# A change to a kernel

A Trainium2 kernel in Tile. Each change is traced through the code before it is run; then its result is given, and at the end why.

## The inputs

From the reference program:

~~~python
D_MODEL = 1024
BATCH = 1
SEQ = 512
DEPTH = 2
MEM_TOKENS = 256
N_BRANCH = 4
BRANCH_DIM = 512
CONV_DIM = 512
CONV_WIDTH = 3
DSA_HEADS = 8
DSA_HEAD_DIM = 64
IDX_HEADS = 8
IDX_DIM = 64
TOPK_MAX = 256
Q_BLOCK = 128
HG_HEADS = 4
HG_DK = 128
HG_DV = 128
HG_CHUNK = 64
MEM_HEADS = 4
MEM_HEAD_DIM = 128
ROPE_THETA = 500000.0
ROT_DIM = DSA_HEAD_DIM // 4
FFN_DIM = ((8 * D_MODEL // 3 + 255) // 256) * 256
EPS = 1e-6
SPLIT_SIZES = (CONV_DIM, CONV_DIM, CONV_DIM,
               DSA_HEADS * DSA_HEAD_DIM, DSA_HEAD_DIM, DSA_HEAD_DIM,
               IDX_HEADS * IDX_DIM, IDX_DIM, IDX_HEADS,
               HG_HEADS * HG_DK, HG_HEADS * HG_DK, HG_HEADS * HG_DV, HG_HEADS * HG_DV,
               MEM_HEADS * MEM_HEAD_DIM,
               N_BRANCH * D_MODEL)
IN_COLS = sum(SPLIT_SIZES)
kernel_name = 'hybrid_gated_conv_dsa_hgrn2_mem'
_drawn_inputs = setup_inputs
def setup_inputs(seed: int = 0) -> dict:
    key = jax.random.key(seed)
    ks = jax.random.split(key, 20)
    f32 = jnp.float32
    def nrm(k, shape, scale):
        return jax.random.normal(k, shape, f32) * scale
    def gain(k, shape):
        return 1.0 + 0.02 * jax.random.normal(k, shape, f32)
    return {
        'x': nrm(ks[0], (BATCH, SEQ, D_MODEL), 1.0),
        'mem': nrm(ks[1], (BATCH, MEM_TOKENS, D_MODEL), 1.0),
        'positions': jnp.broadcast_to(jnp.arange(SEQ, dtype=jnp.int32), (BATCH, SEQ)),
        'norm_mix': gain(ks[2], (DEPTH, D_MODEL)),
        'w_in': nrm(ks[3], (DEPTH, D_MODEL, IN_COLS), D_MODEL ** -0.5),
        'conv_w': nrm(ks[4], (DEPTH, CONV_WIDTH, CONV_DIM), CONV_WIDTH ** -0.5),
        'dsa_q_norm': gain(ks[5], (DEPTH, DSA_HEAD_DIM)),
        'dsa_k_norm': gain(ks[6], (DEPTH, DSA_HEAD_DIM)),
        'hgrn_lower_bounds': nrm(ks[7], (DEPTH, HG_HEADS * HG_DK), 0.5),
        'hgrn_out_norm': gain(ks[8], (DEPTH, HG_DV)),
        'mem_norm': gain(ks[9], (D_MODEL,)),
        'mem_w_kv': nrm(ks[10], (DEPTH, D_MODEL, 2 * MEM_HEADS * MEM_HEAD_DIM), D_MODEL ** -0.5),
        'mem_q_norm': gain(ks[11], (DEPTH, MEM_HEAD_DIM)),
        'mem_k_norm': gain(ks[12], (DEPTH, MEM_HEAD_DIM)),
        'w_lift': nrm(ks[13], (DEPTH, N_BRANCH, BRANCH_DIM, D_MODEL), BRANCH_DIM ** -0.5),
        'w_out': nrm(ks[14], (DEPTH, D_MODEL, D_MODEL), D_MODEL ** -0.5),
        'norm_ffn': gain(ks[15], (DEPTH, D_MODEL)),
        'ffn_w_up': nrm(ks[16], (DEPTH, D_MODEL, 2 * FFN_DIM), D_MODEL ** -0.5),
        'ffn_w_down': nrm(ks[17], (DEPTH, FFN_DIM, D_MODEL), FFN_DIM ** -0.5),
    }
def setup_inputs(seed=0):
    import zlib
    import numpy as np
    out = dict(_drawn_inputs(seed))
    spreads = {}
    factors = {'dsa_q_norm': 8.0,
     'dsa_k_norm': 8.0,
     'hgrn_lower_bounds': 4.192,
     'hgrn_out_norm': 5.98,
     'mem_norm': 8.0,
     'mem_q_norm': 8.0,
     'mem_k_norm': 8.0,
     'norm_ffn': 2.704}
    for name, (base, spread) in spreads.items():
        noise = np.random.default_rng([zlib.crc32(name.encode()), seed]).standard_normal(out[name].shape)
        drawn = base * np.exp(spread * noise) if base else spread * noise
        out[name] = __import__('jax').numpy.asarray(drawn.astype(out[name].dtype))
    for name, factor in factors.items():
        out[name] = (out[name] * factor).astype(out[name].dtype)
    return out
~~~

## The kernel

This version passes the check below. Parts that the changes do not touch are left out, as marked.

~~~python
import math
from contextlib import ExitStack
from itertools import chain
import numpy as np
import concourse.bass as bass
import concourse.tile as tile
from concourse import mybir
from concourse.masks import make_identity
from concourse._compat import with_exitstack
F32 = mybir.dt.float32
F32R = mybir.dt.float32r
I32 = mybir.dt.int32
U8 = mybir.dt.uint8
AF = mybir.ActivationFunctionType
OP = mybir.AluOpType
AX = mybir.AxisListType
PSUM = bass.MemoryType.PSUM
P = 128
S = 512
NT = S // P
D = 1024
KD = D // P
DEPTH = 2
MEM = 256
HD = 64
ROT = 16
TOPK = 128
CH = 64
NCH = S // CH
FF = 2816
EPS = 1e-6
ROPE_THETA = 500000.0
C_AX, C_AB, C_AC, C_DQ, C_DK, C_IQ, C_IK = 0, 512, 1024, 1536, 2048, 2176, 2688
C_GQ, C_GF, C_GI, C_GG, C_MQ, C_GATE = 2760, 3272, 3784, 4296, 4808, 5320
REPL = -3.0e38
NONC = -2.0e38
OFF = -1.0e30
AHEAD = 3000
EARLY = ["mmbcmmbmmbsccsmmcsssmsccbmb", "mmbmmbmmcbsccsmmcsssmsccbmb"]
MM_BUFS = 3
TR_BUFS = 3
AT_BUFS = 2
HB = 2
HG = ["zzzHHlHlHzzzHHHHll", "zzzHHHHllzzzHHHllH"]
WARM = 14
LOOK = ["0000", "0010"]
W_BUFS, RAW_BUFS, G_BUFS, PT_BUFS, PR_BUFS = 3, 2, 4, 2, 5
MV_BUFS, MP_BUFS = 1, 3
R1, R2 = 6, 3
def pieces(value, bits, count):
    out, rest = [], value
    for _ in range(count):
        e = math.floor(math.log2(rest))
        q = 2.0 ** (e - bits + 1)
        c = math.floor(rest / q) * q
        out.append(c)
        rest -= c
    return out + [float(np.float32(rest))]
@with_exitstack
def hybrid_trunk(ctx: ExitStack, tc: tile.TileContext, x, mem, positions, norm_mix, w_in, conv_w,
                 dsa_q_norm, dsa_k_norm, hgrn_lower_bounds, hgrn_out_norm, mem_norm, mem_w_kv,
                 mem_q_norm, mem_k_norm, w_lift, w_out, norm_ffn, ffn_w_up, ffn_w_down, out):
    nc = tc.nc
    act, dve, pe, pool = nc.scalar, nc.vector, nc.tensor, nc.gpsimd
    consts = ctx.enter_context(tc.tile_pool(name="consts", bufs=1))
    start = ctx.enter_context(ExitStack())
    state = ctx.enter_context(tc.tile_pool(name="state", bufs=1))
    wpool = ctx.enter_context(tc.tile_pool(name="weights", bufs=2))
    pmm = ctx.enter_context(tc.tile_pool(name="pmm", bufs=MM_BUFS, space=PSUM))
    pat = ctx.enter_context(tc.tile_pool(name="pat", bufs=2, space=PSUM))
    sp = start.enter_context(tc.tile_pool(name="start", bufs=1))
    order = mybir.DependencyInfo(mybir.DependencyClass.NoSync, mybir.DependencyReason.DATA)
    tables = {AF.Exp: "natural_log_exp_and_others", AF.Ln: "natural_log_exp_and_others",
              AF.Silu: "silu_and_others"}
    table = {"set": None, "load": None, "users": []}
    def A(dst, src, func, **kw):
        name = tables.get(func)
        if name is not None and name != table["set"]:
            load = act.preload_act_table_set(name)
            for u in table["users"]:
                tc.add_manual_dep(load.ins, u.name, order, reason="table set")
            table.update(set=name, load=load.ins, users=[])
        i = act.activation(dst, src, func, **kw)
        if name is not None:
            tc.add_manual_dep(i.ins, table["load"].name, order, reason="table set")
            table["users"].append(i.ins)
        return i
    def mm_ps():
        return pmm.tile([P, 512], F32, name="mm")
    def at_ps():
        return pat.tile([P, 512], F32, name="at", bufs=AT_BUFS)
    def tr_ps():
        return pat.tile([P, 512], F32, name="tr", bufs=TR_BUFS)
    def f(ap):
        return ap.bitcast(F32)
    ident = consts.tile([P, P], F32, name="ident")
    make_identity(nc, ident)
    ones_d = consts.tile([P, P], F32, name="ones_d")
    dve.memset(ones_d, 1.0 / D)
    ones_h = consts.tile([P, P], F32, name="ones_h")
    dve.memset(ones_h, 1.0 / P)
    eps = consts.tile([P, 1], F32, name="eps")
    dve.memset(eps, EPS)
    half = consts.tile([P, 1], F32, name="half")
    dve.memset(half, -math.log(2.0))
    one = consts.tile([P, 1], F32, name="one")
    dve.memset(one, 1.0)
    neg = consts.tile([P, P], F32, name="neg")
    dve.memset(neg, NONC)
    causal_bias = consts.tile([P, P], F32, name="causal_bias")
# ... lines 111 to 113 left out
    future = consts.tile([P, P], U8, name="future")
    dve.tensor_scalar(future, causal_bias, 0.0, None, op0=OP.is_lt)
    tri_f = sp.tile([P, P], F32, name="tri_f")
# ... lines 117 to 119 left out
    tri = consts.tile([P, P], U8, name="tri")
    dve.tensor_copy(tri, tri_f)
    ps = tr_ps()
    for _ in range(WARM):
        pe.matmul(ps[:, :P], ones_d, ones_d, start=True, stop=True)
    rows = sp.tile([P, P], F32, name="rows")
    n_rows = 78
    warm = consts.tile([P, 1], F32, name="warm")
    A(warm, one, AF.Exp)
    mem_in = sp.tile([P, 2, D], F32, name="mem_in")
    nc.sync.dma_start(mem_in, mem[0].rearrange("(t p) d -> p t d", p=P))
    for lo, src in ((0, norm_mix.rearrange("l (c p) -> (l c) p", p=P)),
                    (16, norm_ffn.rearrange("l (c p) -> (l c) p", p=P)),
                    (32, mem_norm.rearrange("(c p) -> c p", p=P)),
                    (40, conv_w.rearrange("l w (c p) -> (l w c) p", p=P)),
                    (64, hgrn_lower_bounds.rearrange("l (c p) -> (l c) p", p=P)),
                    (72, hgrn_out_norm), (74, mem_q_norm), (76, mem_k_norm)):
        (nc.scalar if lo < 40 else nc.sync).dma_start(rows[lo:lo + src.shape[0], :], src)
    prm = consts.tile([P, n_rows], F32, name="prm")
    ps = tr_ps()
    pe.transpose(ps[:, :n_rows], rows[:n_rows, :], ident[:n_rows, :n_rows])
    A(prm, ps[:, :n_rows], AF.Copy)
    def g_mix(l, c):
        return prm[:, l * KD + c:l * KD + c + 1]
    def g_ffn(l, c):
        return prm[:, 16 + l * KD + c:16 + l * KD + c + 1]
    def g_mem(c):
        return prm[:, 32 + c:33 + c]
    def g_conv(l, w, c):
        i = 40 + (l * 3 + w) * 4 + c
        return prm[:, i:i + 1]
    def col(i):
        return prm[:, i:i + 1]
    gq_b, gk_b = [], []
    for l in range(DEPTH):
        a = sp.tile([P, HD], F32, name=f"gq_raw{l}")
        nc.gpsimd.dma_start(a, bass.AP(tensor=dsa_q_norm.tensor, offset=dsa_q_norm.offset + l * HD,
                                       ap=[[0, P], [1, HD]]))
        g = consts.tile([P, HD], F32, name=f"gq{l}")
        dve.tensor_scalar(g, a, HD ** -0.5, None, op0=OP.mult)
        gq_b.append(g)
        b = consts.tile([P, HD], F32, name=f"gk{l}")
        nc.gpsimd.dma_start(b, bass.AP(tensor=dsa_k_norm.tensor, offset=dsa_k_norm.offset + l * HD,
                                       ap=[[0, P], [1, HD]]))
        gk_b.append(b)
    def rstd(dst, ms, y, a):
        A(y, ms, AF.Ln, bias=eps[:, 0:1])
        A(y, y, AF.Exp, scale=-0.5, bias=half[:, 0:1])
        A(a, y, AF.Square, scale=2.0)
        dve.scalar_tensor_tensor(a, ms, EPS, a, op0=OP.add, op1=OP.mult)
        dve.scalar_tensor_tensor(dst, a, 3.0, y, op0=OP.subtract, op1=OP.mult, reverse0=True)
    def rstd_into(dst, ms, scratch, n):
        rstd(dst, ms, scratch(n), scratch(n))
    def small(n, name="small", bufs=12):
        return consts.tile([P, 8], F32, name=name, bufs=bufs)[:, :n]
    def sigmoid(dst, z, e):
        A(e, z, AF.Abs)
        A(e, e, AF.Exp, scale=-1.0)
        A(e, e, AF.Ln, bias=one[:, 0:1])
        dve.scalar_tensor_tensor(e, z, 0.0, e, op0=OP.min, op1=OP.subtract)
        A(dst, e, AF.Exp)
    class Chunk:
        def __init__(self, src, kt, n):
            self.kt, self.step = kt, min(kt, 1024 // n)
            raw = wpool.tile([P, 2048], F32, name="w_raw", bufs=RAW_BUFS)[:, :kt * n].rearrange("p (k n) -> p k n", n=n)
            nc.sync.dma_start(raw, src.rearrange("(k p) n -> p k n", p=P))
            self.parts = []
            for k in range(0, kt, self.step):
                e = min(kt, k + self.step)
                m = (e - k) * n
                hi, lo = (wpool.tile([P, 1024], F32R, name=nm, bufs=W_BUFS)[:, :m].rearrange("p (k n) -> p k n", n=n)
                          for nm in ("w_hi", "w_lo"))
                with tc.high_priority(offset=AHEAD):
                    A(hi, raw[:, k:e], AF.Copy)
                    dve.tensor_sub(lo, raw[:, k:e], f(hi))
                self.parts.append((range(k, e), hi, lo))
        def at(self, k):
            hi, lo = self.parts[k // self.step][1:]
            return hi[:, k % self.step, :], lo[:, k % self.step, :]
        def tile(self, k, j):
            hi, lo = self.at(k)
            return hi[:, j * P:(j + 1) * P], lo[:, j * P:(j + 1) * P]
    def wchunk(src, kt, n):
        return Chunk(src, kt, n)
    def pair(a, k, s=slice(None)):
        return a[0][:, k, s], a[1][:, k, s]
    def features(w, a, js, k0=0, kt=None, pss=None):
        kt = w.kt if kt is None else kt
        pss = [mm_ps() for _ in js] if pss is None else pss
        for ks, _, _ in w.parts:
            for j, ps in zip(js, pss):
                for k in ks:
                    mm3(ps, w.tile(k, j), pair(a, k0 + k), k0 + k == 0, k0 + k == kt - 1)
        return pss
    def tokens(w, a, t, ps, k0=0, kt=None):
        kt = w.kt if kt is None else kt
        for k in range(k0, k0 + w.kt):
            mm3(ps, pair(a, k, slice(t * P, (t + 1) * P)), w.at(k - k0), k == 0, k == kt - 1)
    def tokens_wide(ws, a, kt, pss):
        k0 = 0
        for w in ws:
            for ks, _, _ in w.parts:
                for t, ps in enumerate(pss):
                    for k in ks:
                        mm3(ps, pair(a, k0 + k, slice(t * P, (t + 1) * P)), w.at(k), k0 + k == 0, k0 + k == kt - 1)
            k0 += w.kt
    def mm3(ps, a, b, first, last):
        ah, al = a
        bh, bl = b
        pe.matmul(ps, ah, bh, start=first, stop=False)
        pe.matmul(ps, ah, bl, start=False, stop=False)
        pe.matmul(ps, al, bh, start=False, stop=last)
    x_dram = nc.dram_tensor("x_spill", [P, KD, S], F32, kind="Internal").ap()
    kv_dram = [nc.dram_tensor(f"kv{l}", [P, 4, 2, 2, MEM], F32, kind="Internal").ap() for l in range(DEPTH)]
    def new_h():
        return (state.tile([P, KD, S], F32R, name="h_hi", bufs=1),
                state.tile([P, KD, S], F32R, name="h_lo", bufs=1))
    def h_chunk(h, ssq, c, gain, xs):
        A(h[0][:, c, :], xs, AF.Copy, scale=gain)
        dve.scalar_tensor_tensor(h[1][:, c, :], xs, gain, f(h[0][:, c, :]), op0=OP.mult, op1=OP.subtract)
        if ssq is None:
            return
        if c == 0:
            A(ssq, xs, AF.Square)
        else:
            sq = state.tile([P, S], F32, name="sq", bufs=2)
            A(sq, xs, AF.Square)
            dve.tensor_add(ssq, ssq, sq)
    def new_ssq():
        return state.tile([P, S], F32, name="ssq", bufs=1)
    def scratch512(n):
        return state.tile([P, S], F32, name="sq", bufs=2)[:, :n]
    def column_means(ps, ones, sq, hi, lo):
        A(hi, sq, AF.Copy)
        dve.tensor_sub(lo, sq, f(hi))
        pe.matmul(ps, ones, hi, start=True, stop=False)
        pe.matmul(ps, ones, lo, start=False, stop=True)
    def norm_feature(ssq):
        ps = tr_ps()
        column_means(ps, ones_dr, ssq, *(scratch512(S).bitcast(F32R) for _ in range(2)))
        r = state.tile([P, S], F32, name="rstd", bufs=1)
        rstd(r, ps, scratch512(S), scratch512(S))
        return r
    def norm_token(ssq):
        ps = tr_ps()
        for t in range(NT):
            pe.matmul(ps[:, t:t + 1], ssq[:, t * P:(t + 1) * P], ones_d[:, 0:1], start=True, stop=True)
        r = small(NT, name="rstd_t", bufs=2)
        rstd_into(r, ps[:, :NT], small, NT)
        return r
    def steps(*gens):
        gens = list(gens)
        while gens:
            for g in list(gens):
                if next(g, gens) is gens:
                    gens.remove(g)
    cos2 = consts.tile([P, NT, ROT], F32, name="cos2")
    sin2 = consts.tile([P, NT, ROT], F32, name="sin2")
    pos_i = sp.tile([NT, P], I32, name="pos_i")
    nc.gpsimd.dma_start(pos_i, positions.rearrange("b (c p) -> (b c) p", p=P))
    def rope_tables():
        rp = sp
        pos_f = rp.tile([NT, P], F32, name="pos_f")
        dve.tensor_copy(pos_f, pos_i)
        ps = tr_ps()
        pe.transpose(ps[:, :NT], pos_f, ident[:NT, :NT])
        pos = rp.tile([P, NT], F32, name="pos")
        dve.tensor_copy(pos, ps[:, :NT])
        r = rp.tile([P, NT, ROT // 2], F32, name="r")
        ex = np.arange(0, ROT, 2, dtype=np.float32) / np.float32(ROT)
        freq = np.float32(1.0) / np.power(np.float32(ROPE_THETA), ex, dtype=np.float32)
        for j in range(ROT // 2):
            dve.tensor_scalar(r[:, :, j], pos, float(freq[j]), None, op0=OP.mult)
        r = r.rearrange("p a b -> p (a b)")
        def tt(name):
            return rp.tile([P, NT * ROT // 2], F32, name=name)
        def nearest(dst, src, scale):
            dve.tensor_scalar(dst, src, scale, None, op0=OP.mult)
            dve.tensor_scalar(dst, dst, 1.5 * 2.0 ** 23, None, op0=OP.add)
            dve.tensor_scalar(dst, dst, -1.5 * 2.0 ** 23, None, op0=OP.add)
        n, q, qa, y2, sn, cs, t1 = (tt(f"rope{i}") for i in range(7))
        for period, bits, count in ((2 * math.pi * 4096, 7, 5), (math.pi / 2, 9, 3)):
            nearest(n, r, 1.0 / period)
            for c in pieces(period, bits, count):
                dve.scalar_tensor_tensor(r, n, -c, r, op0=OP.mult, op1=OP.add)
        nearest(q, n, 0.25)
        dve.scalar_tensor_tensor(q, q, -4.0, n, op0=OP.mult, op1=OP.add)
        dve.scalar_tensor_tensor(qa, q, -1.0, q, op0=OP.mult, op1=OP.max)
        dve.tensor_mul(y2, r, r)
        for dst, top in ((sn, 9), (cs, 10)):
            dve.tensor_scalar(dst, y2, -1.0 / (top * (top - 1)), 1.0, op0=OP.mult, op1=OP.add)
            for k in range(top - 2, 1, -2):
                dve.tensor_mul(dst, dst, y2)
                dve.tensor_scalar(dst, dst, -1.0 / (k * (k - 1)), 1.0, op0=OP.mult, op1=OP.add)
        dve.tensor_mul(sn, sn, r)
        dve.tensor_scalar(n, qa, -1.0, 2.0, op0=OP.mult, op1=OP.add)
        dve.tensor_mul(q, q, n)
        dve.tensor_scalar(qa, qa, -1.0, 1.0, op0=OP.mult, op1=OP.add)
        for d, u, v, op in ((sin2, sn, cs, OP.add), (cos2, cs, sn, OP.subtract)):
            dve.tensor_mul(y2, u, qa)
            dve.tensor_mul(t1, v, q)
            dve.tensor_tensor(y2, y2, t1, op=op)
            for hf in range(2):
                dve.tensor_copy(d[:, :, hf * 8:hf * 8 + 8], y2.rearrange("p (a b) -> p a b", b=ROT // 2))
    h = new_h()
    mem_ss = small(2, name="mem_ss", bufs=1)
    mem_r = small(2, name="mem_r", bufs=1)
    mem_sq = sp.tile([P, D], F32, name="mem_sq")
    mt = (sp.tile([P, KD, MEM], F32R, name="mt_hi"), sp.tile([P, KD, MEM], F32R, name="mt_lo"))
    mem_r2, mem_r4 = small(4, name="mem_r2", bufs=1), small(4, name="mem_r4", bufs=1)
    def mem_in_T():
        for c in range(KD):
            ps = tr_ps()
            for t in range(2):
                pe.transpose(ps[:, t * P:(t + 1) * P], mem_in[:, t, c * P:(c + 1) * P], ident)
            A(mt[0][:, c, :], ps[:, :MEM], AF.Copy, scale=g_mem(c))
            dve.scalar_tensor_tensor(mt[1][:, c, :], ps[:, :MEM], g_mem(c), f(mt[0][:, c, :]),
                                     op0=OP.mult, op1=OP.subtract)
        for t in range(2):
            A(mem_sq, mem_in[:, t, :], AF.Square, scale=D ** -0.5, accum_out=mem_ss[:, t:t + 1])
        rstd_into(mem_r, mem_ss, small, 2)
        dve.tensor_copy(mem_r4.rearrange("p (a b) -> p a b", b=2), mem_r[:, :, None].to_broadcast([P, 2, 2]))
        dve.tensor_mul(mem_r2, mem_r4, mem_r4)
    norms = []
    def first_h():
        xin = sp.tile([P, NT, D], F32, name="xin")
        for hf in range(2):
            nc.sync.dma_start(xin[:, 2 * hf:2 * hf + 2, :],
                              x[0, hf * 2 * P:(hf + 1) * 2 * P, :].rearrange("(t p) d -> p t d", p=P))
        xs = small(NT, "xs", 1)
        r_t = small(NT, "rstd_t", 2)
        r_b = state.tile([P, S], F32, name="rstd", bufs=1)
        for t in range(NT):
            A(mem_sq, xin[:, t, :], AF.Square, scale=D ** -0.5, accum_out=xs[:, t:t + 1])
        rstd_into(r_t, xs, small, NT)
        ps = tr_ps()
        for t in range(NT):
            diag = sp.tile([P, P], F32, name="diag", bufs=2)
            dve.tensor_scalar(diag, ident, r_t[:, t:t + 1], float(P), op0=OP.mult, op1=OP.mult)
            pe.matmul(ps[:, t * P:(t + 1) * P], ones_h, diag, start=True, stop=True)
        A(r_b, ps, AF.Copy)
        norms.extend((r_t, r_b))
        xc = sp.tile([P, KD, S], F32, name="xc")
        for c in range(KD):
            ps = tr_ps()
            for t in range(NT):
                pe.transpose(ps[:, t * P:(t + 1) * P], xin[:, t, c * P:(c + 1) * P], ident)
            A(xc[:, c, :], ps, AF.Copy)
            h_chunk(h, None, c, g_mix(0, c), xc[:, c, :])
            if c % 2:
                yield
        nc.scalar.dma_start(x_dram, xc)
    def mem_kv(l):
        kv = sp.tile([P, 4, 2, 2, MEM], F32R, name="kv", bufs=1)
        for q in range(2):
            w = wchunk(mem_w_kv[l][:, q * 256:(q + 1) * 256], KD, 256)
            kus = []
            ms, r = small(4), small(4, "mk_r", 2)
            for t in range(2):
                ps = mm_ps()[:, :256]
                tokens(w, mt, t, ps)
                ku = sp.tile([P, 2, P], F32, name="ku", bufs=3)
                with tc.high_priority(offset=AHEAD):
                    A(ku.rearrange("p a b -> p (a b)"), ps, AF.Copy)
                for j in range(2):
                    sq = sp.tile([P, P], F32, name="mk_sq", bufs=2)
                    A(sq, ku[:, j, :], AF.Square, scale=P ** -0.5, accum_out=ms[:, 2 * t + j:2 * t + j + 1])
                kus.append(ku)
            dve.tensor_mul(ms, ms, mem_r2)
            rstd_into(r, ms, small, 4)
            dve.tensor_mul(r, r, mem_r4)
            for t in range(2):
                for j in range(2):
                    dve.tensor_scalar(kus[t][:, j, :], kus[t][:, j, :], r[:, 2 * t + j:2 * t + j + 1], None, op0=OP.mult)
            for j in range(2):
                ps = tr_ps()[:, :MEM]
                for t in range(2):
                    pe.transpose(ps[:, t * P:(t + 1) * P], kus[t][:, j, :], ident)
                hi, lo = kv[:, 2 * q + j, 0, 0, :], kv[:, 2 * q + j, 0, 1, :]
                A(hi, ps, AF.Copy, scale=col(76 + l))
                dve.scalar_tensor_tensor(lo, ps, col(76 + l), f(hi), op0=OP.mult, op1=OP.subtract)
            nc.scalar.dma_start(kv_dram[l][:, 2 * q:2 * q + 2, 0], f(kv[:, 2 * q:2 * q + 2, 0]))
            yield
        for q in range(2):
            w = wchunk(mem_w_kv[l][:, 512 + q * 256:512 + (q + 1) * 256], KD, 256)
            for t in range(2):
                ps = mm_ps()[:, :256]
                tokens(w, mt, t, ps)
                ps = ps.rearrange("p (h d) -> p h d", d=P)
                hi, lo = (kv[:, 2 * q:2 * q + 2, 1, e, t * P:(t + 1) * P] for e in range(2))
                A(hi, ps, AF.Copy, scale=mem_r[:, t:t + 1])
                dve.scalar_tensor_tensor(lo, ps, mem_r[:, t:t + 1], f(hi), op0=OP.mult, op1=OP.subtract)
            nc.scalar.dma_start(kv_dram[l][:, 2 * q:2 * q + 2, 1], f(kv[:, 2 * q:2 * q + 2, 1]))
            yield
    mem_in_T()
    steps(mem_kv(0), first_h())
    rope_tables()
    steps(mem_kv(1))
    start.close()
    ones_dr = consts.tile([P, P], F32R, name="ones_dr")
    dve.tensor_copy(ones_dr, ones_d)
    ones_hr = consts.tile([P, P], F32R, name="ones_hr")
    dve.tensor_copy(ones_hr, ones_h)
    H4 = 4
    llb = consts.tile([P, H4], F32, name="llb")
    nllb = consts.tile([P, H4], F32, name="nllb")
    inv = consts.tile([P, H4], F32, name="inv")
    a0, a1 = prm[:, 64:68], prm[:, 68:72]
    mx, e0, e1, sm, z0 = (small(H4, name=f"lb{i}", bufs=1) for i in range(5))
    dve.tensor_max(mx, a0, a1)
    dve.tensor_sub(e0, a0, mx)
    dve.tensor_sub(e1, a1, mx)
    A(e0, e0, AF.Exp)
    A(e1, e1, AF.Exp)
    dve.tensor_add(sm, e0, e1)
    dve.reciprocal(sm, sm)
    dve.tensor_mul(e0, e0, sm)
    dve.tensor_mul(e1, e1, sm)
    dve.tensor_add(e1, e0, e1)
    dve.tensor_sub(e1, e1, e0)
    dve.tensor_scalar(mx, e1, 2.0 ** -60, None, op0=OP.max)
    A(mx, mx, AF.Ln)
    dve.tensor_scalar(z0, e1, 0.0, OFF, op0=OP.is_le, op1=OP.mult)
    dve.tensor_add(llb, mx, z0)
    dve.tensor_scalar(nllb, llb, -1.0, None, op0=OP.mult)
    dve.tensor_scalar(inv, e1, -1.0, 1.0, op0=OP.mult, op1=OP.add)
    dve.tensor_scalar(inv, inv, 2.0 ** -60, None, op0=OP.max)
    dve.reciprocal(inv, inv)
    def mixer(l, h, norms, cm, cf):
        mix = cm.enter_context(tc.tile_pool(name="mix", bufs=1, side="right"))
# ... lines 450 to 452 left out
        def new_y():
            return (mix.tile([P, 4, S], F32R, name="y_hi", bufs=2), mix.tile([P, 4, S], F32R, name="y_lo", bufs=2))
        def gate_tile():
            return mix.tile([P, S + 2], F32, name="gate", bufs=G_BUFS)
        def lift(n, y, merged, last=None):
            def gates(m):
                gw = wchunk(w_in[l][:, C_GATE + n * D + m * P:C_GATE + n * D + (m + 2) * P], KD, 256)
                gs = [gate_tile()[:, :S] for _ in range(2)]
                for g, ps in zip(gs, features(gw, h, (0, 1))):
                    with tc.high_priority(offset=AHEAD):
                        dve.tensor_mul(g, ps, r_b)
                    sigmoid(g, g, mix.tile([P, S], F32, name="gate_e", bufs=1))
                return gs
            look = LOOK[l][n] == "1"
            ahead = gates(0) if look else None
            for m in range(0, KD, 2):
                if look:
                    gs, ahead = ahead, gates(m + 2) if m + 2 < KD else None
                else:
                    gs = gates(m)
                lw = wchunk(w_lift[l, n][:, m * P:(m + 2) * P], 4, 256)
                pls = features(lw, y, (0, 1))
                for i in range(2):
                    g, pl = gs[i], pls[i]
                    with tc.high_priority(offset=AHEAD):
                        if n == 3:
                            dve.tensor_mul(merged[:, m + i, :], g, pl)
                        else:
                            dve.tensor_mul(g, g, pl)
                            dve.tensor_add(merged[:, m + i, :], merged[:, m + i, :], g)
                    if last is not None:
                        last(m + i)
                yield
        def pool_(name, side="right"):
            return tc.tile_pool(name=name, bufs=1, side=side, reuse_waits="tile")
        def run(*gens):
            gens = list(gens)
            while gens:
                for g in list(gens):
                    if next(g, gens) is gens:
                        gens.remove(g)
        def script(steps, gens):
            for c in steps:
                next(gens[c], None)
            for name, g in gens.items():
                if name != "s":
                    for _ in g:
                        pass
        def weave(main, back, ratio):
            for _ in main:
                for _ in range(ratio):
                    next(back, None)
            for _ in back:
                pass
        def conv_branch(y):
            for c2 in range(2):
                us = [gate_tile(), gate_tile()]
                w = wchunk(w_in[l][:, C_AX + c2 * 256:C_AX + (c2 + 1) * 256], KD, 256)
                for u, ps in zip(us, features(w, h, (0, 1))):
                    pool.memset(u[:, 0:2], 0.0)
                    with tc.high_priority(offset=AHEAD):
                        dve.tensor_mul(u[:, 2:], ps, r_b)
                yield
                w = wchunk(w_in[l][:, C_AC + c2 * 256:C_AC + (c2 + 1) * 256], KD, 256)
                for j, ps in enumerate(features(w, h, (0, 1))):
                    c, u = 2 * c2 + j, us[j]
# ... lines 519 to 521 left out
                    dve.tensor_mul(u[:, 2:], u[:, 2:], v)
                    A(v, u[:, 0:S], AF.Copy, scale=g_conv(l, 0, c))
                    dve.scalar_tensor_tensor(v, u[:, 1:S + 1], g_conv(l, 1, c), v, op0=OP.mult, op1=OP.add)
                    dve.scalar_tensor_tensor(u[:, 2:], u[:, 2:], g_conv(l, 2, c), v, op0=OP.mult, op1=OP.add)
                    dve.tensor_mul(u[:, 2:], u[:, 2:], r_b)
                yield
                w = wchunk(w_in[l][:, C_AB + c2 * 256:C_AB + (c2 + 1) * 256], KD, 256)
                for j, ps in enumerate(features(w, h, (0, 1))):
                    c, u = 2 * c2 + j, us[j][:, 2:]
# ... lines 531 to 533 left out
                    dve.tensor_sub(y[1][:, c, :], u, f(y[0][:, c, :]))
                yield
        def mem_branch(mp, y_m):
            r2 = small(NT, "r2", 1)
            dve.tensor_mul(r2, r_t, r_t)
            for q in range(2):
                w = wchunk(w_in[l][:, C_MQ + q * 256:C_MQ + (q + 1) * 256], KD, 256)
                kvs = []
                for j in range(2):
                    k = mp.tile([P, 2, MEM], F32R, name="mk", bufs=2)
                    nc.sync.dma_start(f(k), kv_dram[l][:, 2 * q + j, 0])
                    kvs.append(k)
                qgs, rss = [], []
                for j, pq in enumerate(features(w, h, (0, 1))):
                    qh = mp.tile([P, S], F32R, name="qg_hi", bufs=2)
                    ql = mp.tile([P, S], F32R, name="qg_lo", bufs=2)
                    sq = scratch512(S)
                    with tc.high_priority(offset=AHEAD):
                        A(qh, pq, AF.Copy, scale=col(74 + l))
                        A(sq, pq, AF.Square)
                        dve.scalar_tensor_tensor(ql, pq, col(74 + l), f(qh), op0=OP.mult, op1=OP.subtract)
                    pm = tr_ps()
                    for t in range(NT):
                        pe.matmul(pm[:, t:t + 1], sq[:, t * P:(t + 1) * P], ones_h[:, 0:1], start=True, stop=True)
                    ms, rs = small(NT), small(NT, "mrs", 3)
                    dve.tensor_mul(ms, pm[:, :NT], r2)
                    rstd_into(rs, ms, small, NT)
                    dve.scalar_tensor_tensor(rs, rs, P ** -0.5, r_t, op0=OP.mult, op1=OP.mult)
                    qgs.append((qh, ql))
                    rss.append(rs)
                yield
                for j in range(2):
                    hh, rs, k = 2 * q + j, rss[j], kvs[j]
                    v = mp.tile([P, 2, MEM], F32R, name="mv", bufs=MV_BUFS)
                    nc.sync.dma_start(f(v), kv_dram[l][:, hh, 1])
                    for hf in range(2):
                        ps = at_ps()
                        for i in range(2):
                            s = slice((2 * hf + i) * P, (2 * hf + i + 1) * P)
                            mm3(ps[:, i * MEM:(i + 1) * MEM], (qgs[j][0][:, s], qgs[j][1][:, s]),
                                (k[:, 0, :], k[:, 1, :]), True, True)
                        mx, sm = small(2), small(2)
# ... lines 576 to 579 left out
                        for i in range(2):
                            p = mp.tile([P, MEM], F32, name="mprob", bufs=MP_BUFS)
# ... lines 582 to 590 left out
                        ph, pl = (mp.tile([P, 2, 2 * P], F32R, name=nm, bufs=1) for nm in ("mpt_hi", "mpt_lo"))
# ... lines 592 to 602 left out
        def values(hv):
            for q in range(2):
                w = wchunk(w_in[l][:, C_GI + q * 256:C_GI + (q + 1) * 256], KD, 256)
                for t in range(NT):
                    ps = mm_ps()[:, :256]
                    tokens(w, h, t, ps)
                    A(hv[:, t, q * 256:(q + 1) * 256], ps, AF.Copy, scale=r_t[:, t:t + 1])
                yield
        with pool_("dsa") as dp:
            qS = dp.tile([P, 8, S], F32R, name="qS")
            kS = (dp.tile([P, S], F32R, name="k_hi"), dp.tile([P, S], F32R, name="k_lo"))
            pool.memset(f(kS[1][HD:P, :]), 0.0)
            vt = dp.tile([P, NT, HD], F32, name="vt")
            biases = [causal_bias] + [dp.tile([P, (t + 1) * P], F32, name=f"bias{t}") for t in range(1, NT)]
            def dots(ps, q, k, hh, t, n):
                s = slice(t * P, (t + 1) * P)
                pe.matmul(ps, q[:, hh, s], k[0][:, :n], start=True, stop=False)
                pe.matmul(ps, q[:, hh, s], k[1][:, :n], start=False, stop=True)
            def attend(t, dp2, y_b):
                n = (t + 1) * P
                s = slice(t * P, (t + 1) * P)
                for q in range(2):
                    probs = []
                    for i in range(4):
                        ps = at_ps()[:, :n]
                        dots(ps, qS, kS, 4 * q + i, t, n)
                        p = dp2.tile([P, S], F32, name="prob", bufs=PR_BUFS)[:, :n]
# ... lines 630 to 636 left out
                    pt = dp2.tile([P, NT, S], F32, name="pt", bufs=PT_BUFS)
# ... lines 638 to 654 left out
            with pool_("idx") as ip:
                iqS = ip.tile([P, 8, S], F32R, name="iqS")
                ikS = (ip.tile([P, S], F32R, name="ik_hi"), ip.tile([P, S], F32R, name="ik_lo"))
                pool.memset(f(ikS[1][HD:P, :]), 0.0)
                iw = ip.tile([P, NT, 8], F32, name="iw")
                def rope(u, heads, t):
                    v = u[:, :, 0:ROT]
                    c = cos2[:, t:t + 1, :].to_broadcast([P, heads, ROT])
                    s = sin2[:, t:t + 1, :].to_broadcast([P, heads, ROT])
                    a = ip.tile([P, 4, ROT], F32, name="rope_a", bufs=2)[:, :heads]
                    b = ip.tile([P, 4, ROT], F32, name="rope_b", bufs=2)[:, :heads]
                    dve.tensor_mul(a, v, c)
                    dve.tensor_mul(b, v, s)
                    hf = ROT // 2
                    dve.tensor_sub(v[:, :, 0:hf], a[:, :, 0:hf], b[:, :, hf:])
                    dve.tensor_add(v[:, :, hf:], a[:, :, hf:], b[:, :, 0:hf])
                def headnorm(u, heads, gain):
                    sq = ip.tile([P, 4, HD], F32, name="hn_sq", bufs=1)[:, :heads]
                    A(sq, u, AF.Square, scale=HD ** -0.5)
                    ms = small(heads)
                    dve.tensor_reduce(ms, sq, axis=AX.X, op=OP.add)
                    r = small(heads)
                    rstd_into(r, ms, small, heads)
                    dve.tensor_mul(u, u, r[:, :, None].to_broadcast([P, heads, HD]))
                    dve.tensor_mul(u, u, gain[:, None, :].to_broadcast([P, heads, HD]))
                def heads_T(dst, h0, u, heads, t):
                    ps = tr_ps()[:, :heads * HD]
                    for i in range(heads // 2):
                        pe.transpose(ps[:, i * P:(i + 1) * P], u[:, i * P:(i + 1) * P], ident)
                    ps = ps.rearrange("p (a b) -> p a b", b=P)
                    s = slice(t * P, (t + 1) * P)
                    for e in range(2):
                        d = dst[:, h0 + e:h0 + heads:2, s]
                        src = ps[e * HD:(e + 1) * HD]
                        A(d[0:HD], src, AF.Copy)
                        dve.tensor_sub(d[HD:P], src, f(d[0:HD]))
                def unit(ps, t, c0, heads):
                    u = ip.tile([P, 4, HD], F32, name="unit", bufs=3)[:, :heads]
                    A(u.rearrange("p a b -> p (a b)"), ps[:, c0:c0 + heads * HD], AF.Copy, scale=r_t[:, t:t + 1])
                    return u
                def twin(ps, t, c0, norm, dst):
                    u = ip.tile([P, 2, HD], F32, name="twin", bufs=2)
                    A(u[:, 0, :], ps[:, c0:c0 + HD], AF.Copy, scale=r_t[:, t:t + 1])
                    if norm:
                        headnorm(u[:, 0:1], 1, gk_b[l])
                    rope(u[:, 0:1], 1, t)
                    dve.tensor_copy(u[:, 1, :], u[:, 0, :])
                    ps = tr_ps()[:, :P]
                    pe.transpose(ps, u.rearrange("p a b -> p (a b)"), ident)
                    s = slice(t * P, (t + 1) * P)
                    A(dst[0][:, s], ps, AF.Copy)
                    dve.tensor_sub(dst[1][0:HD, s], ps[0:HD], f(dst[0][0:HD, s]))
                def iq_part(ps, t, c0, heads, h0):
                    u = unit(ps, t, c0, heads)
                    rope(u, heads, t)
                    heads_T(iqS, h0, u.rearrange("p a b -> p (a b)"), heads, t)
                def c_kv(ps, t):
                    A(vt[:, t, :], ps[:, 64:128], AF.Copy, scale=r_t[:, t:t + 1])
                    twin(ps, t, 0, True, kS)
                    iq_part(ps, t, 128, 2, 0)
                def c_iq(ps, t):
                    iq_part(ps, t, 0, 4, 2)
                def c_last(ps, t):
                    A(iw[:, t, :], ps[:, 192:200], AF.Copy, scale=r8_t[:, t:t + 1])
                    iq_part(ps, t, 0, 2, 6)
                    twin(ps, t, 128, False, ikS)
                def c_q(q):
                    def go(ps, t):
                        u = unit(ps, t, 0, 4)
                        headnorm(u, 4, gq_b[l])
                        rope(u, 4, t)
                        heads_T(qS, 4 * q, u.rearrange("p a b -> p (a b)"), 4, t)
                    return go
                def select(t):
                    n = (t + 1) * P
                    score = ip.tile([P, S], F32, name="score", bufs=1)[:, :n]
                    for hh in range(8):
                        ps = at_ps()[:, :n]
                        dots(ps, iqS, ikS, hh, t, n)
                        rel = ip.tile([P, S], F32, name="rel", bufs=2)[:, :n]
# ... lines 735 to 742 left out
                    for i in range(TOPK // 8):
                        m8 = ip.tile([P, 8], F32, name="m8", bufs=2)
# ... lines 745 to 749 left out
                def projections():
                    for c0, n, handle in ((C_DK, 256, c_kv), (C_DK + 256, 256, c_iq), (C_DK + 512, 200, c_last),
                                          (C_DQ, 256, c_q(0)), (C_DQ + 256, 256, c_q(1))):
                        w = wchunk(w_in[l][:, c0:c0 + n], KD, n)
                        for t in range(NT):
                            ps = mm_ps()[:, :n]
                            tokens(w, h, t, ps)
                            handle(ps, t)
                        yield
# ... lines 759 to 763 left out
                merged = mgp.tile([P, KD, S], F32, name="merged")
# ... lines 765 to 767 left out
            hv = hvs.enter_context(pool_("hv", "left")).tile([P, NT, 512], F32, name="hv")
            with pool_("att", "left") as dp2:
                weave(chain(lift(0, y_a, merged), values(hv)), chain(*(attend(t, dp2, y_b) for t in range(NT))), R2)
        with pool_("hgrn") as hp:
            y_c = new_y()
            chunk_mult = hp.tile([P, NT, P], F32, name="chunk_mult")
# ... lines 774 to 777 left out
            for i in range(2):
                a_i = hp.tile([P, NT, P], F32, name=f"a_intra{i}")
                pool.memset(a_i, 0.0)
                a_buf.append(a_i)
            def c3(ap):
                return ap.rearrange("p (a b) -> p a b", b=CH)
            def tmp(name, bufs=HB):
                return hp.tile([P, S], F32, name=name, bufs=bufs)
            zs = {}
            def logits():
                for q in range(2):
                    for nm, base in (("zf", C_GF), ("zq", C_GQ), ("zg", C_GG)):
                        w = wchunk(w_in[l][:, base + q * 256:base + (q + 1) * 256], KD, 256)
                        for j, ps in enumerate(features(w, h, (0, 1))):
                            z = zs[nm, 2 * q + j] = tmp(nm, 2)
                            with tc.high_priority(offset=AHEAD):
                                dve.tensor_mul(z, ps, r_b)
                        yield
            def head(hh):
# ... lines 797 to 828 left out
                k_mid = hp.tile([P, NT, CH], F32, name="k_mid")
                dve.tensor_add(k_mid, c3(z)[:, 0::2], to_mid[:, :, None].to_broadcast([P, NT, CH]))
                q_mid = hp.tile([P, NT, CH], F32, name="q_mid")
# ... lines 832 to 857 left out
                kst = hp.tile([P, NT - 1, P], F32, name="kst")
                A(kst, pk[:, :(NT - 1) * P].rearrange("p (a b) -> p a b", b=P), AF.Copy)
                st = hp.tile([P, NT - 1, P], F32, name="st")
# ... lines 861 to 885 left out
                else:
                    column_means(pm, ones_hr, osq, *(hp.tile([P, S], F32R, name=nm) for nm in ("osq_hi", "osq_lo")))
# ... lines 888 to 896 left out
        res = cf.enter_context(tc.tile_pool(name="res", bufs=1))
        xT = res.tile([P, KD, S], F32, name="xT")
        for c in range(KD):
            nc.sync.dma_start(xT[:, c, :], x_dram[:, c, :])
        with pool_("outp") as op:
            mg = (op.tile([P, KD, S], F32R, name="mg_hi"), op.tile([P, KD, S], F32R, name="mg_lo"))
            def last(m):
                A(mg[0][:, m, :], merged[:, m, :], AF.Copy)
                dve.tensor_sub(mg[1][:, m, :], merged[:, m, :], f(mg[0][:, m, :]))
# ... lines 906 to 909 left out
        return h2, ssq2, xT
    def residual(xT, w2d, a, kt, cols, h2, ssq2, gain, spill=False, done=None):
        for m0 in range(0, KD, cols // P):
            ws = []
# ... lines 914 to 923 left out
            for j in range(cols // P):
# ... lines 925 to 930 left out
                if done is not None:
                    done(m)
    def final(x_tok, w2d, a, kt):
        for m0 in range(0, D, 512):
            cols = slice(m0, m0 + 512)
# ... lines 936 to 946 left out
    def ffn(l, h, ssq, xT):
# ... lines 948 to 951 left out
        def transposed(m):
            ps = tr_ps()
            for t in range(NT):
                pe.transpose(ps[:, t * P:(t + 1) * P], xT[:, m, t * P:(t + 1) * P], ident)
            A(x_tok[:, :, m * P:(m + 1) * P], ps.rearrange("p (a b) -> p a b", b=P), AF.Copy)
        with tc.tile_pool(name="ffn", bufs=1) as fp:
            for f0, f1 in parts:
                kt = 2 * (f1 - f0)
                a = (fp.tile([P, 12, S], F32R, name="a_hi")[:, :kt], fp.tile([P, 12, S], F32R, name="a_lo")[:, :kt])
                for fc in range(f0, f1):
                    wg = wchunk(ffn_w_up[l][:, fc * 256:(fc + 1) * 256], KD, 256)
                    wu = wchunk(ffn_w_up[l][:, FF + fc * 256:FF + (fc + 1) * 256], KD, 256)
                    gs = [fp.tile([P, S], F32, name="fg", bufs=2) for _ in range(2)]
                    us = [fp.tile([P, S], F32, name="fu", bufs=2) for _ in range(2)]
# ... lines 966 to 982 left out
                if last:
                    x_tok = fp.tile([P, NT, D], F32, name="x_tok")
# ... lines 985 to 993 left out
_INS = ['x', 'mem', 'positions', 'norm_mix', 'w_in', 'conv_w', 'dsa_q_norm', 'dsa_k_norm',
        'hgrn_lower_bounds', 'hgrn_out_norm', 'mem_norm', 'mem_w_kv', 'mem_q_norm', 'mem_k_norm',
        'w_lift', 'w_out', 'norm_ffn', 'ffn_w_up', 'ffn_w_down']
_OUTS = [((1, 512, 1024), 'float32')]
def kernel(**inputs):
# ... lines 999 to 1005 left out
    for name in _INS:
        a = _np.ascontiguousarray(inputs[name])
        arrays[f"in_{name}_dram"] = a
        args.append(nc.dram_tensor(f"in_{name}_dram", a.shape, _mybir.dt.from_np(a.dtype), kind="ExternalInput").ap())
    for i, (shape, dtype) in enumerate(_OUTS):
        dt = _mybir.dt.from_np(_np.dtype(dtype))
        args.append(nc.dram_tensor(f"out_{i}_dram", shape, dt, kind="ExternalOutput").ap())
# ... lines 1013 to 1018 left out
~~~

## The check

Each version is built for the chip and then run in the instruction-level simulator with its race detector on. The run must end, and the outputs must be finite and agree with the reference within bounds. A version can fail by a data race, a semaphore race, a deadlock, NaN or inf, wrong values, a read of memory that it has not written, or a refusal by the build. The simulator fills memory that was never written with NaN and refuses most reads of bytes that still belong to an earlier tile. Tile gives a tile its slot at its first write; tiles of one tag take their slots in the order in which the code first writes them, while other ready work may be reordered; a deadlock over slots is found when the kernel is built.

## Change 1, to the kernel above

~~~diff
--- before.py
+++ after.py
@@ -127,24 +127,29 @@
     warm = consts.tile([P, 1], F32, name="warm")
     A(warm, one, AF.Exp)
     mem_in = sp.tile([P, 2, D], F32, name="mem_in")
+    mem_row = sp.tile([KD, P], F32, name="mem_row")
+    nc.sync.dma_start(mem_row, mem_norm.rearrange("(c p) -> c p", p=P))
     nc.sync.dma_start(mem_in, mem[0].rearrange("(t p) d -> p t d", p=P))
     for lo, src in ((0, norm_mix.rearrange("l (c p) -> (l c) p", p=P)),
                     (16, norm_ffn.rearrange("l (c p) -> (l c) p", p=P)),
-                    (32, mem_norm.rearrange("(c p) -> c p", p=P)),
                     (40, conv_w.rearrange("l w (c p) -> (l w c) p", p=P)),
                     (64, hgrn_lower_bounds.rearrange("l (c p) -> (l c) p", p=P)),
                     (72, hgrn_out_norm), (74, mem_q_norm), (76, mem_k_norm)):
-        (nc.scalar if lo < 40 else nc.sync).dma_start(rows[lo:lo + src.shape[0], :], src)
+        (nc.scalar if lo < 40 else nc.gpsimd).dma_start(rows[lo:lo + src.shape[0], :], src)
+    mem_g = consts.tile([P, KD], F32, name="mem_g")
     prm = consts.tile([P, n_rows], F32, name="prm")
-    ps = tr_ps()
-    pe.transpose(ps[:, :n_rows], rows[:n_rows, :], ident[:n_rows, :n_rows])
-    A(prm, ps[:, :n_rows], AF.Copy)
+    def columns(dst, src, n, since=None):
+        ps = tr_ps()
+        i = pe.transpose(ps[:, :n], src[:n, :], ident[:n, :n])
+        if since is not None:
+            tc.add_manual_dep(i.ins, since.ins.name, order, reason="transposes first")
+        return A(dst, ps[:, :n], AF.Copy)
     def g_mix(l, c):
         return prm[:, l * KD + c:l * KD + c + 1]
     def g_ffn(l, c):
         return prm[:, 16 + l * KD + c:16 + l * KD + c + 1]
     def g_mem(c):
-        return prm[:, 32 + c:33 + c]
+        return mem_g[:, c:c + 1]
     def g_conv(l, w, c):
         i = 40 + (l * 3 + w) * 4 + c
         return prm[:, i:i + 1]
@@ -179,20 +184,27 @@
         dve.scalar_tensor_tensor(e, z, 0.0, e, op0=OP.min, op1=OP.subtract)
         A(dst, e, AF.Exp)
     class Chunk:
-        def __init__(self, src, kt, n):
+        def __init__(self, src, kt, n, held=False):
             self.kt, self.step = kt, min(kt, 1024 // n)
             raw = wpool.tile([P, 2048], F32, name="w_raw", bufs=RAW_BUFS)[:, :kt * n].rearrange("p (k n) -> p k n", n=n)
-            nc.sync.dma_start(raw, src.rearrange("(k p) n -> p k n", p=P))
+            loads.append(nc.sync.dma_start(raw, src.rearrange("(k p) n -> p k n", p=P)))
             self.parts = []
+            self.rest = self.make(raw)
+            for _ in range(1 if held else kt):
+                next(self.rest, None)
+        def make(self, raw):
+            kt, n = self.kt, raw.shape[2]
             for k in range(0, kt, self.step):
                 e = min(kt, k + self.step)
                 m = (e - k) * n
                 hi, lo = (wpool.tile([P, 1024], F32R, name=nm, bufs=W_BUFS)[:, :m].rearrange("p (k n) -> p k n", n=n)
                           for nm in ("w_hi", "w_lo"))
                 with tc.high_priority(offset=AHEAD):
-                    A(hi, raw[:, k:e], AF.Copy)
-                    dve.tensor_sub(lo, raw[:, k:e], f(hi))
+                    splits.append(A(hi, raw[:, k:e], AF.Copy))
+                    low = dve.tensor_sub(lo, raw[:, k:e], f(hi))
+                lowered.append(low)
                 self.parts.append((range(k, e), hi, lo))
+                yield
         def at(self, k):
             hi, lo = self.parts[k // self.step][1:]
             return hi[:, k % self.step, :], lo[:, k % self.step, :]
@@ -223,10 +235,13 @@
                     for k in ks:
                         mm3(ps, pair(a, k0 + k, slice(t * P, (t + 1) * P)), w.at(k), k0 + k == 0, k0 + k == kt - 1)
             k0 += w.kt
+    copies, lows, loads, splits, lowered, turned = [], [], [], [], [], []
     def mm3(ps, a, b, first, last):
         ah, al = a
         bh, bl = b
-        pe.matmul(ps, ah, bh, start=first, stop=False)
+        i = pe.matmul(ps, ah, bh, start=first, stop=False)
+        if turned:
+            tc.add_manual_dep(i.ins, turned.pop().ins.name, order, reason="transposes first")
         pe.matmul(ps, ah, bl, start=False, stop=False)
         pe.matmul(ps, al, bh, start=False, stop=last)
     x_dram = nc.dram_tensor("x_spill", [P, KD, S], F32, kind="Internal").ap()
@@ -328,18 +343,39 @@
     mt = (sp.tile([P, KD, MEM], F32R, name="mt_hi"), sp.tile([P, KD, MEM], F32R, name="mt_lo"))
     mem_r2, mem_r4 = small(4, name="mem_r2", bufs=1), small(4, name="mem_r4", bufs=1)
     def mem_in_T():
+        first = []
+        columns(mem_g, mem_row, KD)
+        idle = at_ps()
+        keep = None
         for c in range(KD):
+            if c == 4:
+                first.append(Chunk(mem_w_kv[0][:, :256], KD, 256, True))
             ps = tr_ps()
             for t in range(2):
-                pe.transpose(ps[:, t * P:(t + 1) * P], mem_in[:, t, c * P:(c + 1) * P], ident)
-            A(mt[0][:, c, :], ps[:, :MEM], AF.Copy, scale=g_mem(c))
-            dve.scalar_tensor_tensor(mt[1][:, c, :], ps[:, :MEM], g_mem(c), f(mt[0][:, c, :]),
-                                     op0=OP.mult, op1=OP.subtract)
+                i = pe.transpose(ps[:, t * P:(t + 1) * P], mem_in[:, t, c * P:(c + 1) * P], ident)
+                if t == 0 and keep is not None:
+                    tc.add_manual_dep(i.ins, keep.ins.name, order, reason="in between")
+            keep = pe.matmul(idle[:, :P], ones_d, ones_d, start=True, stop=True)
+            tc.add_manual_dep(keep.ins, i.ins.name, order, reason="in between")
+            copies.append(A(mt[0][:, c, :], ps[:, :MEM], AF.Copy, scale=g_mem(c)))
+            lows.append(dve.scalar_tensor_tensor(mt[1][:, c, :], ps[:, :MEM], g_mem(c), f(mt[0][:, c, :]),
+                                                 op0=OP.mult, op1=OP.subtract))
+            if c == 4:
+                tc.add_manual_dep(copies[4].ins, splits[0].ins.name, order, reason="weights first")
+                tc.add_manual_dep(lows[4].ins, lowered[0].ins.name, order, reason="weights first")
+            if c == 3:
+                turned.append(i)
+        next(first[0].rest)
+        tc.add_manual_dep(splits[1].ins, copies[7].ins.name, order, reason="copies first")
+        tc.add_manual_dep(lowered[1].ins, lows[7].ins.name, order, reason="copies first")
+        columns(prm, rows, n_rows, i)
         for t in range(2):
-            A(mem_sq, mem_in[:, t, :], AF.Square, scale=D ** -0.5, accum_out=mem_ss[:, t:t + 1])
+            square = A(mem_sq, mem_in[:, t, :], AF.Square, scale=D ** -0.5, accum_out=mem_ss[:, t:t + 1])
+            tc.add_manual_dep(square.ins, splits[1].ins.name, order, reason="copies first")
         rstd_into(mem_r, mem_ss, small, 2)
         dve.tensor_copy(mem_r4.rearrange("p (a b) -> p a b", b=2), mem_r[:, :, None].to_broadcast([P, 2, 2]))
         dve.tensor_mul(mem_r2, mem_r4, mem_r4)
+        return first
     norms = []
     def first_h():
         xin = sp.tile([P, NT, D], F32, name="xin")
@@ -372,7 +408,7 @@
     def mem_kv(l):
         kv = sp.tile([P, 4, 2, 2, MEM], F32R, name="kv", bufs=1)
         for q in range(2):
-            w = wchunk(mem_w_kv[l][:, q * 256:(q + 1) * 256], KD, 256)
+            w = first_chunk.pop() if first_chunk else wchunk(mem_w_kv[l][:, q * 256:(q + 1) * 256], KD, 256)
             kus = []
             ms, r = small(4), small(4, "mk_r", 2)
             for t in range(2):
@@ -411,7 +447,7 @@
                 dve.scalar_tensor_tensor(lo, ps, mem_r[:, t:t + 1], f(hi), op0=OP.mult, op1=OP.subtract)
             nc.scalar.dma_start(kv_dram[l][:, 2 * q:2 * q + 2, 1], f(kv[:, 2 * q:2 * q + 2, 1]))
             yield
-    mem_in_T()
+    first_chunk = mem_in_T()
     steps(mem_kv(0), first_h())
     rope_tables()
     steps(mem_kv(1))
@@ -429,8 +465,9 @@
     dve.tensor_max(mx, a0, a1)
     dve.tensor_sub(e0, a0, mx)
     dve.tensor_sub(e1, a1, mx)
-    A(e0, e0, AF.Exp)
-    A(e1, e1, AF.Exp)
+    for e in (e0, e1):
+        i = A(e, e, AF.Exp)
+        tc.add_manual_dep(i.ins, splits[2].ins.name, order, reason="weights first")
     dve.tensor_add(sm, e0, e1)
     dve.reciprocal(sm, sm)
     dve.tensor_mul(e0, e0, sm)
~~~

### Trace

1. The diff, hunk by hunk.
   - Startup loads: new `mem_row` `[8, 128]` in `sp`, and a sync DMA into it from `mem_norm`. The entry `(32, mem_norm...)` leaves the loop over `rows`. Small loads with `lo >= 40` move from sync to gpsimd. New `mem_g` `[128, 8]`. The direct transpose into `prm` becomes the function `columns`, and `g_mem` reads `mem_g`.
   - `Chunk`: the split loop becomes the generator `make`, with `held`. The lists `loads`, `splits` and `lowered` are appended to.
   - `mm3`: one NoSync edge through `turned`.
   - `mem_in_T`: `columns(mem_g, ...)`, an `idle` bank of tag `at` with 8 `keep` matmuls, a held chunk at c = 4, edges, a late `columns(prm, rows, n_rows, i)`, and a returned list.
   - `mem_kv`: pops `first_chunk`. The call site stores the list.
   - `e0` and `e1`: edges to `splits[2]`.

2. Who writes `rows` now? `rows = sp.tile([P, P], F32, name="rows")` has no memset in the printed lines between it and the loop. The loop writes:
   - lo 0: `norm_mix`, 2 x 8 = 16 rows, 0..15.
   - lo 16: `norm_ffn`, 16 rows, 16..31.
   - lo 40: `conv_w`, 2 x 3 x 4 = 24 rows, 40..63.
   - lo 64: lower bounds, 2 x 4 = 8 rows, 64..71.
   - lo 72, 74, 76: two rows each, 72..77.

   Rows 32..39 were the eight rows of `mem_norm`, and that entry is the removed line. The replacement DMA goes to `mem_row`, a different tile.

3. Who reads `rows`? `columns(prm, rows, n_rows, i)` runs `pe.transpose(ps[:, :n], src[:n, :], ident[:n, :n])` with n = 78, so `src[:78, :]` covers partitions 0..77, including 32..39. Those eight partitions x 512 bytes have no writer under that name. Could the pool hand over bytes that hold something finite? `sp` is entered at the start with bufs=1 and `rows` has its own tag, so no printed line puts an earlier tile there. The bytes are in the never-written state, filled with NaN.

4. Does it matter that `g_mem` no longer uses columns 32..39 of `prm`? The transposing instruction reads the rows whatever its consumers use. By the Trainium skill's TensorE page, a PE transpose takes the data as one operand and the identity as the other, `out = in.T @ identity`. If evaluated as products, every output of partition p sums NaN x 0 from the eight unwritten rows, so all 78 columns would be NaN. If values are passed through, PSUM columns 32..39 are still NaN, and `A(dst, ps[:, :n], AF.Copy)` copies them into `prm`. Either way unwritten bytes are read on every schedule.

5. The new `mem_g` path: `mem_row` is fully written (8 x 128), `ident[:8, :8]` matches, and the output is `ps[:, :8]`, copied into `mem_g` `[P, 8]`. `g_mem(c)` for c = 0..7 stays inside. This path is sound, and Tile orders the DMA, the transpose and the copy.

6. Edge direction. In `A`, `tc.add_manual_dep(load.ins, u.name, ...)` makes the new load follow old users, so the first argument follows the second. In `mem_in_T`, `keep` of trip c follows transpose `i` of trip c, and the t = 0 transpose of trip c + 1 follows that `keep`. Trip 0 skips it because `keep is None`. Trip 7 leaves one trailing `keep`. No cycle appears on the tensor engine.

7. The c = 4 edges: is `splits[0]` this chunk? No Chunk is built earlier, so `splits` is empty until the held one. Its constructor runs one `next`, covering k = 0..3 (step = min(8, 1024 // 256) = 4), giving `splits[0]` and `lowered[0]`. `copies[4]` and `lows[4]` then exist and follow them. The split needs only the `w_raw` DMA and fresh weight slots, neither of which depends on `copies[4]`.

8. `next(first[0].rest)` makes the second part, k = 4..7, slot 2 of W_BUFS = 3. `splits[1]` follows `copies[7]`, which needs the transposes of c = 7. Those wait for a `tr` slot, freed by the copies of c = 4 and before, which wait on `splits[0]` only. The chain ends at the DMA. The squares follow `splits[1]`, with nothing pointing back. `at(7)` picks `parts[1]`, which is present before `mem_kv` uses it.

9. An unheld Chunk calls `next(self.rest, None)` kt times. With kt = 8 and step 4 that is two parts and then defaults. For n = 200 the step is 5, with parts 0..4 and 5..7. For lift chunks kt = 4 gives one part. The parts equal the old ones.

10. PSUM: `idle` takes one of the two `at` slots, `mm` 3 + `at` 2 + `tr` 3 = 8 banks, unchanged. The `keep` matmuls have start and stop set and fp32 operands from SBUF. Nothing reads `idle`, and Tile can release it after the eighth. The `mm3` edge points to the c = 3 transpose, already written, so it is not circular. `turned` is popped once.

11. `splits[2]` exists by the `e0` stage: the second chunk of `mem_kv(0)` appended it. The gpsimd loads are fp32 to fp32 and write SBUF from DRAM, which is legal for SWDGE. `first_chunk` is assigned before `mem_kv` bodies run. The added SBUF is 512 + 32 bytes per partition. The parts left out are untouched by the diff.

12. Weighing: steps 5 to 11 turn up no fault in slots, edges or operands. Steps 2 to 4 leave a certain one: the 78-row transpose reads `rows[32:40]`, whose only writer was deleted. The nearest rival label is NaN on the way, since that is how the unwritten bytes show themselves, but the root and first event is the read itself. The forecast is a failure by a read of memory never written, at the `prm` transpose.

Verdict before the run: it reads memory that it has not written, or goes out of bounds (chance of passing: 5 in 100).

### Result

The version produced NaN or inf.

~~~text
NonfiniteError: tr_221 has 1024 nan elements, 10.256410256410255%
~~~

## Trying a fix

Steps 2 to 4 found this fault: `tr_221` is the 78-column transpose output, 128 x 78 = 9984 elements, and rows 32..39 give 8 x 128 = 1024 NaN, 10.256 percent. A repair can write `rows[32:40]`; a memset does so and leaves the `mem_row` path intact.

~~~diff
--- before.py
+++ after.py
@@ -125,4 +125,5 @@
     rows = sp.tile([P, P], F32, name="rows")
     n_rows = 78
+    dve.memset(rows[32:40, :], 0.0)
     warm = consts.tile([P, 1], F32, name="warm")
     A(warm, one, AF.Exp)
~~~

The loads cover rows 0..31 and 40..77, and the memset covers 32..39, so all 78 rows are finite before the transpose, which Tile orders after them. Columns 32..39 of `prm` become zeros that no printed line reads, since `g_mem` uses `mem_g`. The memset starts on a quadrant boundary and takes no new space. The remaining risk is a second fault hidden so far, in the ordering edges or the held chunk; steps 5 to 11 make that unlikely. Chance of passing: 90 in 100.

The patched version passed the check.

The run confirms that with `rows[32:40]` written the whole version passes, though the patched version was not run on a chip. The patch cures the fault: the transpose now reads defined bytes. It gives up no part of the change and costs one small memset. Packing the later rows down to 70 and shifting the `prm` indices would also mend it. The edges, the held chunk and the moved loads passed only together.

## Why change 1 failed

Three things decide here: the simulator fills memory never written with NaN, the transpose's read of those bytes was allowed, and the check fails a version for NaN. The message names the NaN in `tr_221`, an intermediate tile, not in an output of the kernel. Before the change, the entry `(32, mem_norm.rearrange("(c p) -> c p", p=P))` filled the gap between `norm_ffn` and `conv_w`, so all the transposed rows were written.

By the printed lines, a chip is harmed only if a NaN or an infinity left in those bytes spreads to other columns: `g_mem` uses `mem_g`, `g_ffn` ends at 31 and `g_conv` starts at 40. Whether the identity products let it spread is open and was not run.

The trace in hindsight. The cause was right; the way it surfaces was not. Steps 2 and 3 decided it. Step 12 is false in taking "the read itself" for the first event and in forecasting "a failure by a read of memory never written": the read was allowed, and the check stopped on the NaN in the transpose's output. Step 4 left two cases open, "all 78 columns would be NaN" or columns 32..39 only; the count in the message settles the second for the simulator. Step 8 is too narrow at "which wait on `splits[0]` only": the `tr` slot of c = 4 is also read by `lows[4]`, which follows `lowered[0]`, but that chain also ends at the `w_raw` DMA, so its conclusion stands. The patched version built and passed, so the slots and edges of steps 6 to 10 made no deadlock there.

To carry over. When a load into a slice of a packed staging tile is moved to its own tile, check that every instruction spanning the old slice still reads only written rows, even if the resulting columns have no reader.
